# Modulated hybrid block: chunked gated linear attention, gated convolution, and FFN

A Trainium2 kernel in Tile, and a series of changes to it. Each change is traced through the code, then its result is given.

The kernel normalises 512 tokens and 256 context tokens, transposes them into `xsT` and `xcT`, and modulates them into fp32r high and low halves held in `h` and `hc`. A loop over four heads runs chunked gated linear attention in both directions. Gate projections, a convolution branch, the mixing projection, a second norm and a feed-forward layer follow, and most projections use three matmuls per product (`mm3`). Weights stream through four-slot `raw`, `whi` and `wlo` tags, while long-lived tiles sit in `u2` (44 slots) and `ux` (35 slots), and PSUM is divided into three `ps` and five `pg` banks. The conditioning vectors for later stages are built a piece at a time by `ada_tick`, whose results the following call adds in. Tile derives all semaphores from the order in which the code reads and writes tiles.

## The inputs

The reference program's inputs, by name, type and shape:

~~~text
x: float32 [1, 512, 1024]
c: float32 [1, 1024]
ctx: float32 [1, 256, 1024]
c_ctx: float32 [1024]
w_ada: float32 [1, 1024, 6144]
b_ada: float32 [1, 6144]
g_mix: float32 [1, 1024]
w_in: float32 [1, 1024, 8224]
w_dec_up: float32 [1, 2, 16, 512]
b_dec: float32 [1, 2, 512]
g_head: float32 [1, 256]
w_gla_out: float32 [1, 1024, 1024]
w_conv: float32 [1, 3, 1024]
w_conv_out: float32 [1, 1024, 1024]
w_mix_out: float32 [1, 1024, 1024]
g_ffn: float32 [1, 1024]
w_ffn_in: float32 [1, 1024, 5632]
w_ffn_out: float32 [1, 2816, 1024]
g_final: float32 [1024]
~~~

## The kernel

This version passes the check below.

~~~python
from contextlib import ExitStack
import concourse.bass as bass
import concourse.tile as tile
from concourse import mybir
from concourse._compat import with_exitstack
from concourse.masks import make_identity
F32 = mybir.dt.float32
F32R = mybir.dt.float32r
BF16 = mybir.dt.bfloat16
U8 = mybir.dt.uint8
AF = mybir.ActivationFunctionType
ALU = mybir.AluOpType
PSUM = bass.MemoryType.PSUM
P = 128
D = 1024
KT = D // P
T = 512
TC = 256
NT = T // P
NC_ = TC // P
H = 4
HV = 256
CH = 64
DFF = 2816
FT = DFF // P
EPS = 1e-6
INV_TAU = 1.0 / 16.0
QSCALE = 128.0 ** -0.5
CQ, CK, CV, CG, CD = 0, 512, 1024, 2048, 3072
CCB, CCC, CCH, CGA, CGB = 3104, 4128, 5152, 6176, 7200
R_GM, R_GF, R_BA, R_GH, R_BD, R_WC, R_N = 0, 8, 16, 64, 66, 74, 98
@with_exitstack
def hybrid_block(ctx: ExitStack, tc: tile.TileContext, x, c, ctxt, c_ctx, w_ada, b_ada, g_mix, w_in,
                 w_dec_up, b_dec, g_head, w_gla_out, w_conv, w_conv_out, w_mix_out, g_ffn,
                 w_ffn_in, w_ffn_out, g_final, out):
    nc = tc.nc
    x, ctxt, out = x[0], ctxt[0], out[0]
    w_ada, w_in, w_gla_out, w_conv_out, w_mix_out = (w[0] for w in (w_ada, w_in, w_gla_out, w_conv_out, w_mix_out))
    w_ffn_in, w_ffn_out = w_ffn_in[0], w_ffn_out[0]
    cst = ctx.enter_context(tc.tile_pool(name="cst", bufs=1))
    wp = ctx.enter_context(tc.tile_pool(name="wp", bufs=3))
    up = ctx.enter_context(tc.tile_pool(name="up", bufs=1))
    sm = ctx.enter_context(tc.tile_pool(name="sm", bufs=4))
    ps = ctx.enter_context(tc.tile_pool(name="ps", bufs=8, space=PSUM))
    NU = 44
    NX = 35
    def u2(name, dt=F32, shape=(P, 512)):
        return up.tile(list(shape), dt, tag="u2", name=name, bufs=NU)
    def ux(name, dt=F32, shape=(P, 512)):
        return ep.tile(list(shape), dt, tag="ux", name=name, bufs=NX)
    def bank(name, shape=(P, 512)):
        return ps.tile(list(shape), F32, tag="ps", name=name, bufs=3)
    def gbank(name, shape=(P, 512)):
        return ps.tile(list(shape), F32, tag="pg", name=name, bufs=5)
    def f32(ap):
        return ap.bitcast(F32)
    def split(src, hi, lo):
        nc.scalar.copy(hi, src)
        nc.vector.tensor_sub(lo, src, f32(hi))
    def raw_unit(src, name):
        a, b = src.shape[0] // P, src.shape[1]
        r = wp.tile([P, a, b], F32, tag="raw", name=f"r_{name}", bufs=4)
        nc.sync.dma_start(r, src.rearrange("(a p) b -> p a b", p=P))
        return r
    def split_raw(r, name):
        shp = list(r.shape)
        hi = wp.tile(shp, F32R, tag="whi", name=f"h_{name}", bufs=4)
        lo = wp.tile(shp, F32R, tag="wlo", name=f"l_{name}", bufs=4)
        split(r, hi, lo)
        return hi, lo
    class Slab:
        def __init__(self, w, c0, n, name, k0=0, k1=KT):
            per = 1024 // n
            self.u = []
            for k in range(k0, k1, per):
                e = min(k + per, k1)
                hl = split_raw(raw_unit(w[k * P:e * P, c0:c0 + n], f"{name}_{k}"), f"{name}_{k}")
                self.u += [(hl, i) for i in range(e - k)]
            self.k0 = k0
        def at(self, k, cs):
            (hi, lo), i = self.u[k - self.k0]
            return hi[:, i, cs], lo[:, i, cs]
    def mm3(o, a, b, start, stop):
        nc.tensor.matmul(o, a[0], b[0], start=start, stop=False)
        nc.tensor.matmul(o, a[0], b[1], start=False, stop=False)
        nc.tensor.matmul(o, a[1], b[0], start=False, stop=stop)
    def rstd_of(ss, n, width, name):
        r = sm.tile([P, n], F32, tag=f"rs{n}", name=f"rs_{name}")
        nc.scalar.activation(r, ss, AF.Sqrt, bias=eps, scale=1.0 / width)
        nc.vector.reciprocal(r, r)
        return r
    c_rows = cst.tile([16, P], F32, name="c_rows")
    nc.sync.dma_start(c_rows[0:8, :], c.rearrange("o (r f) -> (o r) f", f=P))
    nc.sync.dma_start(c_rows[8:16, :], c_ctx.rearrange("(r f) -> r f", f=P))
    w_ada_v = w_ada[:, :2 * D].rearrange("(q a p) (s f) -> q p a s f", q=2, p=P, s=2)
    def ada_load(f):
        us = []
        for q in range(2):
            u = wp.tile([P, 4, 2, P], F32, tag="raw", name=f"r_wa{f}_{q}", bufs=4)
            for s_ in range(2):
                nc.sync.dma_start(u[:, :, s_, :], w_ada_v[q][:, :, s_, f * P:(f + 1) * P])
            us.append(u)
        return us
    wa = {0: ada_load(0)}
    ident = cst.tile([P, P], F32, name="ident")
    make_identity(nc, ident)
    eps = cst.tile([P, 1], F32, name="eps")
    nc.vector.memset(eps, EPS)
    ones = cst.tile([P, P], F32, name="ones")
    nc.vector.memset(ones, 1.0)
    cps = bank("cps")
    nc.tensor.transpose(cps[:, :16], c_rows, ident[:16, :16])
    c2 = cst.tile([P, 16], F32, name="c2")
    nc.scalar.activation(c2, cps[:, :16], AF.Silu)
    c2v = c2.rearrange("p (s k) -> p k s", s=2)
    vrow = u2("vrow")
    vec = cst.tile([P, R_N], F32, name="vec")
    nbdec = cst.tile([P, 2 * H], F32, name="nbdec")
    def small_vectors():
        for r0, src in ((R_GM, g_mix), (R_GF, g_ffn), (R_BA, b_ada), (R_GH, g_head)):
            n = src.shape[1] // P
            nc.sync.dma_start(vrow[r0:r0 + n, :P], src.rearrange("o (r f) -> (o r) f", f=P))
        nc.sync.dma_start(vrow[R_BD:R_BD + 8, :P], b_dec[0].rearrange("d (r f) -> (d r) f", f=P))
        nc.sync.dma_start(vrow[R_WC:R_WC + 24, :P], w_conv[0].rearrange("d (r f) -> (d r) f", f=P))
        vps = bank("vps")
        nc.tensor.transpose(vps[:, :R_N], vrow[:R_N, :P], ident[:R_N, :R_N])
        nc.vector.tensor_copy(vec, vps[:, :R_N])
        nc.vector.tensor_scalar_mul(nbdec, vec[:, R_BD:R_BD + 2 * H], -1.0)
    hp = tc.alloc_tile_pool(name="hp", bufs=1)
    xsT = hp.tile([P, KT, T], F32, name="xsT")
    xcT = hp.tile([P, KT, TC], F32, name="xcT")
    def tokens(i):
        src, dst, j = (x, xsT, i) if i < NT else (ctxt, xcT, i - NT)
        xt = hp.tile([P, D], F32, tag="xt", name=f"xt{i}", bufs=4)
        nc.sync.dma_start(xt, src[j * P:(j + 1) * P, :])
        junk = hp.tile([P, D], F32, tag="jk", name=f"junk{i}", bufs=1)
        ss = sm.tile([P, 1], F32, tag="ss", name=f"ss{i}")
        nc.scalar.activation(junk, xt, AF.Square, accum_out=ss)
        r = rstd_of(ss, 1, D, f"x{i}")
        nc.vector.tensor_scalar_mul(xt, xt, r)
        for hh_ in range(2):
            tp = gbank(f"xtp{i}_{hh_}", (P, 4, P))
            for k in range(4):
                nc.tensor.transpose(tp[:, k, :], xt[:, (hh_ * 4 + k) * P:(hh_ * 4 + k + 1) * P], ident)
            if hh_ == 0:
                nc.scalar.copy(dst[:, :4, j * P:(j + 1) * P], tp)
            else:
                nc.vector.tensor_copy(dst[:, 4:, j * P:(j + 1) * P], tp)
    modT = cst.tile([P, KT, 2, 2], F32, name="modT")
    gs = cst.tile([P, KT, 2], F32, name="gs")
    rows = {}
    def ada_rows(f):
        rows[f] = gbank(f"ada{f}")
        for q in range(2):
            for k in range(4):
                nc.tensor.matmul(rows[f][0:2, :256], c2v[:, q * 4 + k, :], wa[f][q][:, k].rearrange("p s f -> p (s f)"),
                                 start=(q + k == 0), stop=(q == 1 and k == 3))
    h, hc = [], []
    def modulate(f):
        rsb = sm.tile([2, 256], F32, tag="adar", name=f"adar{f}", bufs=2)
        nc.vector.tensor_copy(rsb, rows[f][0:2, :256])
        cp = gbank(f"adac{f}")
        for s_ in range(2):
            nc.tensor.transpose(cp[:, 2 * s_:2 * s_ + 2], rsb[:, s_ * P:(s_ + 1) * P], ident[0:2, 0:2])
        nc.vector.tensor_tensor(modT[:, f], cp[:, 0:4].rearrange("p (s c) -> p s c", s=2),
                                vec[:, R_BA + f:R_BA + f + KT + 1:KT].unsqueeze(2).broadcast_to([P, 2, 2]), ALU.add)
        nc.vector.scalar_tensor_tensor(gs[:, f, :], modT[:, f, 1, :], 1.0,
                                       vec[:, R_GM + f:R_GM + f + 1].broadcast_to([P, 2]), ALU.add, ALU.mult)
        for src, dst, j in ((xcT, hc, 1), (xsT, h, 0)):
            if j:
                t = u2(f"hc{f}", F32R, (P, 2, TC))
                hi, lo = t[:, 0, :], t[:, 1, :]
            else:
                hi, lo = u2(f"hh{f}", F32R), u2(f"hl{f}", F32R)
            g_, sh = gs[:, f, j:j + 1], modT[:, f, 0, j:j + 1]
            nc.scalar.activation(hi, src[:, f, :], AF.Identity, scale=g_, bias=sh)
            nc.vector.tensor_scalar(src[:, f, :], src[:, f, :], g_, sh, ALU.mult, ALU.add)
            nc.vector.tensor_sub(lo, src[:, f, :], f32(hi))
            dst.append((hi, lo))
    tokens(0)
    wa[1] = ada_load(1)
    ada_rows(0)
    for i in range(1, NT):
        tokens(i)
    ada_rows(1)
    small_vectors()
    for f in range(2, KT):
        wa[f] = ada_load(f)
        if f == 2:
            for i in range(NC_):
                tokens(NT + i)
        ada_rows(f)
        modulate(f - 2)
    modulate(KT - 2)
    modulate(KT - 1)
    hp.release()
    smask = cst.tile([P, TC + T], BF16, name="smask")
    nc.vector.memset(smask, 1.0)
    nc.vector.memset(smask.rearrange("p (n c) -> p n c", c=CH)[:, :, 0:1], 0.0)
    zeros = cst.tile([P, T], BF16, name="zeros")
    nc.vector.memset(zeros, 0.0)
    masks = []
    for d in range(2):
        m = u2(f"m{d}")
        s = 1 if d == 0 else -1
        nc.gpsimd.memset(m, 1.0)
        nc.gpsimd.affine_select(out=m[:, :P], in_=m[:, :P], compare_op=ALU.is_ge, fill=0.0, base=0,
                                pattern=[[s, P]], channel_multiplier=-s)
        mk = cst.tile([P, NT, P], U8, name=f"mask{d}")
        for s_ in range(NT):
            nc.vector.tensor_copy(mk[:, s_, :], m[:, :P])
        masks.append(mk)
    def proj(slab, j, name, rhs=None, lo=0, n=T, o=None):
        rhs = rhs or h
        o = bank(name) if o is None else o
        for k in range(KT):
            mm3(o[:, lo:lo + n], slab.at(k, slice(j * P, (j + 1) * P)),
                (rhs[k][0][:, lo:lo + n], rhs[k][1][:, lo:lo + n]), k == 0, k == KT - 1)
        return o
    wdu = cst.tile([P, 512], F32R, name="wdu")
    wraw = u2("wraw")
    whi_ = u2("wdhi", F32R)
    for d in range(2):
        for r in range(4):
            nc.sync.dma_start(wraw[d * 64 + r * 16:d * 64 + r * 16 + 16, :], w_dec_up[0, d])
    nc.vector.tensor_copy(whi_, wraw)
    for d in range(2):
        a = d * 64
        nc.vector.tensor_copy(wdu[a:a + 32, :], f32(whi_)[a:a + 32, :])
        nc.vector.tensor_sub(wdu[a + 32:a + 64, :], wraw[a + 32:a + 64, :], f32(whi_)[a + 32:a + 64, :])
    ddT = cst.tile([P, TC + T], F32R, name="ddT")
    gp = tc.alloc_tile_pool(name="gp", bufs=1)
    og = []
    def g3(name, bufs, dt=F32, tag="g3"):
        return gp.tile([P, TC + T], dt, tag=tag, name=name, bufs=bufs)
    TP = []
    for d in range(2):
        t = gp.tile([P, NT, P], F32, name=f"TP{d}")
        nc.vector.memset(t, 0.0)
        TP.append(t)
    for hd in range(H):
        n = HV + 32 if hd == 0 else HV
        units = []
        per = 1024 // n
        for k in range(0, KT, per):
            e = min(k + per, KT)
            r = wp.tile([P, e - k, n], F32, tag="raw", name=f"r_v{hd}_{k}", bufs=4)
            nc.sync.dma_start(r[:, :, :HV], w_in[k * P:e * P, CV + hd * HV:CV + (hd + 1) * HV].rearrange("(a p) b -> p a b", p=P))
            if hd == 0:
                nc.sync.dma_start(r[:, :, HV:], w_in[k * P:e * P, CD:CD + 32].rearrange("(a p) b -> p a b", p=P))
            hi, lo = split_raw(r, f"v{hd}_{k}")
            units += [(hi[:, i, :], lo[:, i, :]) for i in range(e - k)]
        v = []
        for i in range(NC_ + NT):
            o = bank(f"v{hd}_{i}")
            for k in range(KT):
                a = hc[k] if i < NC_ else h[k]
                j = (i if i < NC_ else i - NC_) * P
                a = (a[0][:, j:j + P], a[1][:, j:j + P])
                mm3(o[:, :n], a, units[k], k == 0, k == KT - 1)
            t = gp.tile([P, HV], F32, tag="v", name=f"v{hd}_{i}", bufs=12)
            nc.scalar.copy(t, o[:, :HV])
            v.append(t)
            if hd == 0:
                st = gp.tile([P, 2, 2, 2, 16], F32, tag="st", name=f"st{i}", bufs=2)
                ddr = o[:, HV:HV + 32].rearrange("p (d r) -> p d r", d=2)
                ddh = gp.tile([P, 2, 16], F32R, tag="ddh", name=f"ddh{i}", bufs=2)
                nc.vector.tensor_copy(ddh, ddr)
                for m in range(2):
                    nc.vector.tensor_copy(st[:, :, m, 0, :], f32(ddh))
                    nc.vector.tensor_sub(st[:, :, m, 1, :], ddr, f32(ddh))
                tp = bank(f"ddt{i}")
                nc.tensor.transpose(tp[:, :P], st.rearrange("p a b c d -> p (a b c d)"), ident)
                nc.vector.tensor_copy(ddT[:, i * P:(i + 1) * P], tp[:, :P])
        r = []
        for q in range(2):
            t = wp.tile([P, 4, 256], F32, tag="raw", name=f"r_kq{hd}_{q}", bufs=4)
            nc.sync.dma_start(t[:, :, 0:P], w_in[q * 512:(q + 1) * 512, CK + hd * P:CK + (hd + 1) * P].rearrange("(a p) b -> p a b", p=P))
            nc.sync.dma_start(t[:, :, P:], w_in[q * 512:(q + 1) * 512, CQ + hd * P:CQ + (hd + 1) * P].rearrange("(a p) b -> p a b", p=P))
            r.append(split_raw(t, f"kq{hd}_{q}"))
        kq = Slab.__new__(Slab)
        kq.u, kq.k0 = [(r[k // 4], k % 4) for k in range(KT)], 0
        kT = g3(f"kT{hd}", 2, tag="kT")
        o = proj(kq, 0, f"kc{hd}", rhs=hc, n=TC)
        nc.scalar.copy(kT[:, :TC], o[:, :TC])
        o = proj(kq, 0, f"kl{hd}")
        nc.scalar.copy(kT[:, TC:], o)
        o = proj(kq, 1, f"q{hd}")
        qT = gp.tile([P, T], F32, tag="qT", name=f"qT{hd}", bufs=2)
        nc.vector.tensor_scalar_mul(qT, o, QSCALE)
        oacc = []
        for i in range(2):
            oacc.append(gbank(f"o{hd}{i}", (P, 2, HV)))
            nc.tensor.matmul(oacc[i].rearrange("p s c -> p (s c)"), zeros[:, :P], zeros, start=True, stop=False)
        t1s, las = [], []
        for d in range(2):
            bd = vec[:, R_BD + d * H + hd:R_BD + d * H + hd + 1]
            nbd = nbdec[:, d * H + hd:d * H + hd + 1]
            t1, la = g3(f"t1_{hd}{d}", 4), g3(f"la_{hd}{d}", 4)
            for (o0, n_) in ((0, TC), (TC, T)):
                z = gbank(f"z{hd}{d}{o0}")
                nc.tensor.matmul(z[:, :n_], wdu[d * 64:(d + 1) * 64, hd * P:(hd + 1) * P], ddT[d * 64:(d + 1) * 64, o0:o0 + n_],
                                 start=True, stop=True)
                nc.scalar.activation(t1[:, o0:o0 + n_], z[:, :n_], AF.Abs, bias=bd)
                nc.scalar.activation(la[:, o0:o0 + n_], z[:, :n_], AF.Relu, bias=nbd, scale=-1.0)
            nc.scalar.activation(t1, t1, AF.Exp, scale=-1.0)
            t1s.append(t1)
            las.append(la)
        for d in range(2):
            nc.scalar.activation(t1s[d], t1s[d], AF.Ln, bias=1.0)
            nc.vector.tensor_add(las[d], las[d], t1s[d])
        for d in range(2):
            la = las[d]
            b = g3(f"b_{hd}{d}", 4)
            if d == 0:
                nc.vector.tensor_tensor_scan(b, smask, la, 0.0, ALU.mult, ALU.add)
                mid, last = CH // 2 - 1, CH - 1
                first_half, second_half = 0, 1
            else:
                nc.vector.tensor_tensor_scan(b[:, ::-1], smask, la[:, ::-1], 0.0, ALU.mult, ALU.add)
                mid, last = CH // 2, 0
                first_half, second_half = 1, 0
            bc = b.rearrange("p (n c) -> p n c", c=CH)
            NCH = (TC + T) // CH
            NLC = T // CH
            lat = bc[:, TC // CH:, :]
            X1 = gp.tile([P, NLC, CH], F32, tag="g2", name=f"X1_{hd}{d}", bufs=6)
            nc.vector.tensor_tensor(X1, lat, lat[:, :, mid:mid + 1].broadcast_to([P, NLC, CH]), ALU.subtract)
            k2 = g3(f"k2_{hd}{d}", 4)
            k2c = k2.rearrange("p (n c) -> p n c", c=CH)
            nc.vector.tensor_tensor(k2c, bc, bc[:, :, last:last + 1].broadcast_to([P, NCH, CH]), ALU.subtract)
            q1 = gp.tile([P, T], F32, tag="g2", name=f"q1_{hd}{d}", bufs=6)
            k1 = gp.tile([P, T], F32, tag="g2", name=f"k1_{hd}{d}", bufs=6)
            q2 = gp.tile([P, T], F32, tag="g2", name=f"q2_{hd}{d}", bufs=6)
            X1f = X1.rearrange("p n c -> p (n c)")
            nc.scalar.activation(q1, X1f, AF.Exp, scale=-INV_TAU)
            nc.scalar.activation(k1, X1f, AF.Exp, scale=INV_TAU)
            nc.scalar.activation(q2, b[:, TC:], AF.Exp, scale=-INV_TAU)
            nc.scalar.activation(k2, k2, AF.Exp, scale=INV_TAU)
            ed = sm.tile([P, NCH], F32, tag="ed", name=f"ed{hd}{d}")
            nc.scalar.activation(ed, bc[:, :, last], AF.Exp, scale=-INV_TAU)
            nc.vector.tensor_mul(q1, q1, qT)
            nc.vector.tensor_mul(k1, k1, kT[:, TC:])
            nc.vector.tensor_mul(q2, q2, qT)
            nc.vector.tensor_mul(k2, k2, kT)
            F = gbank(f"F{hd}{d}", (P, NT, P))
            nc.tensor.matmul(F.rearrange("p s c -> p (s c)"), zeros[:, :P], zeros, start=True, stop=True)
            HC = CH // 2
            for s_ in range(NT):
                for c_ in range(2):
                    for hf in range(2):
                        ko = c_ * CH + hf * HC
                        q0, q1_ = (c_ * CH, (c_ + 1) * CH) if hf == first_half else (ko, ko + HC)
                        nc.tensor.matmul(F[ko:ko + HC, s_, q0:q1_], k1[:, s_ * P + ko:s_ * P + ko + HC],
                                         q1[:, s_ * P + q0:s_ * P + q1_], start=True, stop=True)
                ko, qo = first_half * CH, second_half * CH
                nc.tensor.matmul(F[ko:ko + CH, s_, qo:qo + CH], k2[:, TC + s_ * P + ko:TC + s_ * P + ko + CH],
                                 q2[:, s_ * P + qo:s_ * P + qo + CH], start=True, stop=True)
            nc.vector.copy_predicated(TP[d], masks[d], F)
            ed2 = ed.rearrange("p (s a) -> p s a", a=2)
            NS = NCH // 2
            q2p = q2.rearrange("p (s a c) -> p s a c", a=2, c=CH)
            k2p = k2.rearrange("p (s a c) -> p s a c", a=2, c=CH)
            nc.vector.tensor_tensor(q2p[:, :, second_half, :], q2p[:, :, second_half, :],
                                    ed2[:, NC_:, first_half:first_half + 1].broadcast_to([P, NT, CH]), ALU.mult)
            nc.vector.tensor_tensor(k2p[:, :, first_half, :], k2p[:, :, first_half, :],
                                    ed2[:, :, second_half:second_half + 1].broadcast_to([P, NS, CH]), ALU.mult)
            dec = sm.tile([P, NS], F32, tag="dec", name=f"dec{hd}{d}")
            nc.vector.tensor_tensor(dec, ed2[:, :, 0], ed2[:, :, 1], ALU.mult)
            order = list(range(NS)) if d == 0 else [1, 0] + list(range(NS - 1, NC_ - 1, -1))
            S = None
            for idx, s_ in enumerate(order):
                if s_ >= NC_:
                    i = s_ - NC_
                    nc.tensor.matmul(oacc[i // 2][:, i % 2, :], q2[:, i * P:(i + 1) * P], S, start=False, stop=False)
                if idx == NS - 1:
                    break
                tp = gbank(f"kt{hd}{d}{s_}")
                nc.tensor.transpose(tp[:, :P], k2[:, s_ * P:(s_ + 1) * P], ident)
                kt = gp.tile([P, P], F32, tag="kt", name=f"kt{hd}{d}{s_}", bufs=4)
                nc.scalar.copy(kt, tp[:, :P])
                kv = gbank(f"kv{hd}{d}{s_}")
                nc.tensor.matmul(kv[:, :HV], kt, v[s_], start=True, stop=True)
                Sn = gp.tile([P, HV], F32, tag="S", name=f"S{hd}{d}{s_}", bufs=4)
                if S is None:
                    nc.vector.tensor_copy(Sn, kv[:, :HV])
                else:
                    nc.vector.scalar_tensor_tensor(Sn, S, dec[:, s_:s_ + 1], kv[:, :HV], ALU.mult, ALU.add)
                S = Sn
        pf = gp.tile([P, T], F32, tag="g2", name=f"pf{hd}", bufs=6)
        nc.vector.tensor_add(pf, TP[0].rearrange("p s c -> p (s c)"), TP[1].rearrange("p s c -> p (s c)"))
        ss = sm.tile([P, NT], F32, tag="sso", name=f"sso{hd}")
        ops = []
        for s_ in range(NT):
            o = oacc[s_ // 2][:, s_ % 2, :]
            sl = slice(s_ * P, (s_ + 1) * P)
            nc.tensor.matmul(o, pf[:, sl], v[NC_ + s_], start=False, stop=s_ % 2 == 1)
            ops.append(o)
        for s_ in range(NT):
            junk = gp.tile([P, HV], F32, tag="junk", name=f"ju{hd}{s_}")
            nc.scalar.activation(junk, ops[s_], AF.Square, accum_out=ss[:, s_:s_ + 1])
        r = rstd_of(ss, NT, HV, f"o{hd}")
        ot = [gbank(f"ot{hd}{j}") for j in range(2)]
        for s_ in range(NT):
            on = gp.tile([P, HV], F32, tag="on", name=f"on{hd}{s_}", bufs=2)
            nc.scalar.mul(on, ops[s_], r[:, s_:s_ + 1])
            for j in range(2):
                nc.tensor.transpose(ot[j][:, s_ * P:(s_ + 1) * P], on[:, j * P:(j + 1) * P], ident)
        for j in range(2):
            t = u2(f"og{hd}{j}")
            nc.vector.tensor_scalar_mul(t, ot[j], vec[:, R_GH + j:R_GH + j + 1])
            og.append(t)
    for hd in range(H):
        sl_ = Slab(w_in, CG + hd * HV, HV, f"g{hd}")
        for j in range(2):
            o = proj(sl_, j, f"g{hd}_{j}")
            t = u2(f"sg{hd}_{j}")
            nc.scalar.activation(t, o, AF.Silu)
            nc.vector.tensor_mul(og[2 * hd + j], og[2 * hd + j], t)
    mg = []
    for pr in range(KT // 2):
        sl_ = Slab(w_in, CGB + pr * 256, 256, f"gb{pr}")
        for j in range(2):
            o = proj(sl_, j, f"gb{pr}{j}")
            t = u2(f"m{pr}{j}")
            nc.scalar.activation(t, o, AF.Sigmoid)
            mg.append(t)
    gp.release()
    ep = ctx.enter_context(tc.tile_pool(name="ep", bufs=1))
    mod2 = cst.tile([P, 16], F32, name="mod2")
    gates = {}
    ada_todo = [(2, q) for q in range(4)] + [(3, q) for q in range(4)] + [(4, q) for q in range(4)] + [(5, q) for q in range(4)]
    ada_open = []
    def ada_tick():
        for m, q, acc in ada_open:
            o = gbank(f"ad{m}{q}")
            if m in (2, 5):
                nc.tensor.matmul(o[:, :256], ones, acc, start=True, stop=True)
                g_ = gates[m][q // 2][:, (q % 2) * 256:(q % 2 + 1) * 256]
                nc.vector.tensor_add(g_, g_, o[:, :256])
            else:
                for j in range(2):
                    nc.tensor.matmul(o[:, 2 * j:2 * j + 2], acc[:, j * P:(j + 1) * P], ones[:, 0:2], start=True, stop=True)
                c_ = (m - 3) * KT + 2 * q
                nc.vector.tensor_tensor(mod2[:, c_:c_ + 2], o[:, 0:4].rearrange("p (f s) -> p f s", s=2)[:, :, 0],
                                        vec[:, R_BA + 24 + c_:R_BA + 24 + c_ + 2], ALU.add)
        ada_open.clear()
        if not ada_todo:
            return
        m, q = ada_todo.pop(0)
        if m in (2, 5) and q == 0:
            gates[m] = [u2(f"gt{m}{i}") for i in range(2)]
            for i in range(2):
                nc.sync.dma_start(gates[m][i], b_ada[0, m * D + i * 512:m * D + (i + 1) * 512].partition_broadcast(P))
        acc = u2(f"acc{m}{q}", F32, (P, 256))
        for z in range(2):
            c0 = m * D + q * 256
            w_ = raw_unit(w_ada[z * 512:(z + 1) * 512, c0:c0 + 256], f"wa{m}{q}_{z}")
            for k in range(4):
                ck = c2[:, z * 4 + k:z * 4 + k + 1]
                if z + k == 0:
                    nc.vector.tensor_scalar_mul(acc, w_[:, k, :], ck)
                else:
                    nc.vector.scalar_tensor_tensor(acc, w_[:, k, :], ck, acc, ALU.mult, ALU.add)
        ada_open.append((m, q, acc))
    ROWS, GW = T // CH, 64
    cu = []
    for pr in range(KT // 2):
        ada_tick()
        sl_ = Slab(w_in, CCC + pr * 256, 256, f"cc{pr}")
        ccs = []
        for j in range(2):
            o = proj(sl_, j, f"cc{pr}{j}")
            t = ux(f"cc{pr}{j}")
            nc.scalar.copy(t, o)
            ccs.append(t)
        ada_tick()
        sl_ = Slab(w_in, CCH + pr * 256, 256, f"ch{pr}")
        ucs = []
        for j in range(2):
            ct = 2 * pr + j
            o = proj(sl_, j, f"ch{pr}{j}")
            t = ux(f"u{ct}", F32, (P, ROWS, GW))
            nc.vector.tensor_mul(t, o.rearrange("p (r w) -> p r w", w=GW), ccs[j].rearrange("p (r w) -> p r w", w=GW))
            uc = ux(f"uc{ct}", F32, (P, ROWS, GW))
            w_ = [vec[:, R_WC + i * KT + ct:R_WC + i * KT + ct + 1] for i in range(3)]
            nc.vector.tensor_scalar_mul(uc, t, w_[1])
            nc.vector.scalar_tensor_tensor(uc[:, :, 1:], t[:, :, :GW - 1], w_[0], uc[:, :, 1:], ALU.mult, ALU.add)
            nc.vector.scalar_tensor_tensor(uc[:, :, :GW - 1], t[:, :, 1:], w_[2], uc[:, :, :GW - 1], ALU.mult, ALU.add)
            ucs.append(uc)
        ada_tick()
        sl_ = Slab(w_in, CCB + pr * 256, 256, f"cb{pr}")
        for j in range(2):
            o = proj(sl_, j, f"cb{pr}{j}")
            t = ux(f"cbu{pr}{j}")
            nc.vector.tensor_mul(t, o, ucs[j].rearrange("p r w -> p (r w)"))
            hi, lo = ux(f"cuh{pr}{j}", F32R), ux(f"cul{pr}{j}", F32R)
            split(t, hi, lo)
            cu.append((hi, lo))
    for pr in range(KT // 2):
        ada_tick()
        sl_ = Slab(w_conv_out, pr * 256, 256, f"co{pr}")
        for j in range(2):
            o = proj(sl_, j, f"yc{pr}{j}", rhs=cu)
            nc.vector.tensor_mul(mg[2 * pr + j], o, mg[2 * pr + j])
    oghl = []
    for i, t in enumerate(og):
        hi, lo = ux(f"ogh{i}", F32R), ux(f"ogl{i}", F32R)
        split(t, hi, lo)
        oghl.append((hi, lo))
    me = []
    for pr in range(KT // 2):
        ada_tick()
        sl_ = Slab(w_in, CGA + pr * 256, 256, f"ga{pr}")
        sa = []
        for j in range(2):
            o = proj(sl_, j, f"ga{pr}{j}")
            t = ux(f"sa{pr}{j}")
            nc.scalar.activation(t, o, AF.Sigmoid)
            sa.append(t)
        sl_ = Slab(w_gla_out, pr * 256, 256, f"go{pr}")
        for j in range(2):
            i = 2 * pr + j
            o = proj(sl_, j, f"yg{pr}{j}", rhs=oghl)
            t = ux(f"yg{pr}{j}")
            nc.vector.tensor_mul(t, o, sa[j])
            nc.vector.tensor_add(t, t, mg[i])
            hi, lo = ux(f"meh{i}", F32R), ux(f"mel{i}", F32R)
            split(t, hi, lo)
            me.append((hi, lo))
    gs2 = cst.tile([P, KT], F32, name="gs2")
    nc.vector.scalar_tensor_tensor(gs2, mod2[:, KT:], 1.0, vec[:, R_GF:R_GF + KT], ALU.add, ALU.mult)
    x1 = []
    for t in range(NT):
        xt = [u2(f"x1_{t}{i}") for i in range(2)]
        for i in range(2):
            nc.sync.dma_start(xt[i], x[t * P:(t + 1) * P, i * 512:(i + 1) * 512])
        x1.append(xt)
    sso = cst.tile([P, NT, 2], F32, name="ssm")
    h2 = [(u2(f"h2h{k}", F32R), u2(f"h2l{k}", F32R)) for k in range(KT)]
    def norm2(t):
        ss = sm.tile([P, 1], F32, tag="ss", name=f"s2_{t}")
        nc.vector.tensor_add(ss, sso[:, t, 0:1], sso[:, t, 1:2])
        r = rstd_of(ss, 1, D, f"f{t}")
        dg = sm.tile([P, P], F32, tag="dg", name=f"dg{t}", bufs=2)
        nc.vector.tensor_scalar_mul(dg, ident, r)
        for q in range(2):
            tp = gbank(f"x1t{t}{q}", (P, 4, P))
            for k in range(4):
                nc.tensor.matmul(tp[:, k, :], x1[t][q][:, k * P:(k + 1) * P], dg, start=True, stop=True)
            tmp = u2(f"h2t{t}{q}", F32, (P, 4, P))
            for k in range(4):
                kk = 4 * q + k
                g_, sh = gs2[:, kk:kk + 1], mod2[:, kk:kk + 1]
                hi, lo = (a[:, t * P:(t + 1) * P] for a in h2[kk])
                nc.scalar.activation(hi, tp[:, k, :], AF.Identity, scale=g_, bias=sh)
                nc.vector.tensor_scalar(tmp[:, k, :], tp[:, k, :], g_, sh, ALU.mult, ALU.add)
                nc.vector.tensor_sub(lo, tmp[:, k, :], f32(hi))
    for ch in range(2):
        sl_ = Slab(w_mix_out, ch * 512, 512, f"mx{ch}")
        for t in range(NT):
            o = bank(f"mx{ch}{t}")
            for k in range(KT):
                mm3(o, tuple(a[:, t * P:(t + 1) * P] for a in me[k]), sl_.at(k, slice(0, 512)), k == 0, k == KT - 1)
            tmp = u2(f"mt{ch}{t}")
            nc.vector.tensor_mul(tmp, o, gates[2][ch])
            nc.vector.tensor_add(x1[t][ch], x1[t][ch], tmp)
            nc.scalar.activation(tmp, x1[t][ch], AF.Square, accum_out=sso[:, t, ch:ch + 1])
            if ch == 1:
                norm2(t)
    act = []
    for pr in range(FT // 2):
        fa = Slab(w_ffn_in, pr * 256, 256, f"fa{pr}")
        fb = Slab(w_ffn_in, DFF + pr * 256, 256, f"fb{pr}")
        todo = [(fa, 0), (fa, 1), (fb, 0), (fb, 1)]
        if pr == 0:
            obs = [gbank(f"f{pr}{i}") for i in range(4)]
            for c0 in (0, 256):
                for (sl_, j), o in zip(todo, obs):
                    proj(sl_, j, "", rhs=h2, lo=c0, n=256, o=o)
        else:
            obs = [proj(sl_, j, f"f{pr}{i}", rhs=h2) for i, (sl_, j) in enumerate(todo)]
        for j in range(2):
            sil = u2(f"sil{pr}{j}")
            nc.scalar.activation(sil, obs[j], AF.Silu)
            nc.vector.tensor_mul(sil, sil, obs[2 + j])
            mk = ux if len(act) < 15 else u2
            hi, lo = mk(f"ah{pr}{j}", F32R), mk(f"al{pr}{j}", F32R)
            split(sil, hi, lo)
            act.append((hi, lo))
    gfb = [u2(f"gfb{i}") for i in range(2)]
    for i in range(2):
        nc.sync.dma_start(gfb[i], g_final[i * 512:(i + 1) * 512].partition_broadcast(P))
    sso = cst.tile([P, NT, 2], F32, name="ssf")
    KL = 16
    for ch in range(2):
        sl_ = Slab(w_ffn_out, ch * 512, 512, f"fo{ch}", 0, FT)
        obs = [(gbank if (t + ch) % 2 else bank)(f"fo{ch}{t}") for t in range(NT)]
        steps = [(k, t) for k in range(KL) for t in range(NT)] + [(k, t) for t in range(NT) for k in range(KL, FT)]
        for k, t in steps:
            mm3(obs[t], tuple(a[:, t * P:(t + 1) * P] for a in act[k]), sl_.at(k, slice(0, 512)), k == 0, k == FT - 1)
        for t in range(NT):
            tmp = u2(f"ft{ch}{t}")
            nc.vector.tensor_mul(tmp, obs[t], gates[5][ch])
            nc.vector.tensor_add(x1[t][ch], x1[t][ch], tmp)
            nc.scalar.activation(tmp, x1[t][ch], AF.Square, accum_out=sso[:, t, ch:ch + 1])
            if ch == 1:
                ss = sm.tile([P, 1], F32, tag="ss", name=f"sf{t}")
                nc.vector.tensor_add(ss, sso[:, t, 0:1], sso[:, t, 1:2])
                r = rstd_of(ss, 1, D, f"fin{t}")
                for i in range(2):
                    nc.vector.scalar_tensor_tensor(x1[t][i], x1[t][i], r, gfb[i], ALU.mult, ALU.mult)
                    nc.sync.dma_start(out[t * P:(t + 1) * P, i * 512:(i + 1) * 512], x1[t][i])
_INS = ["x", "c", "ctx", "c_ctx", "w_ada", "b_ada", "g_mix", "w_in", "w_dec_up", "b_dec", "g_head", "w_gla_out",
        "w_conv", "w_conv_out", "w_mix_out", "g_ffn", "w_ffn_in", "w_ffn_out", "g_final"]
_OUTS = [((1, 512, 1024), "float32")]
def kernel(**inputs):
    import numpy as _np
    import concourse.bacc as _bacc
    import concourse.tile as _tile
    from concourse import mybir as _mybir
    from concourse.bass_utils import run_bass_kernel_spmd as _run
    nc = _bacc.Bacc("TRN2", target_bir_lowering=False, num_devices=1, dynamic_dma_scratch_size=1024)
    arrays, args = {}, []
    for name in _INS:
        a = _np.ascontiguousarray(inputs[name])
        arrays[f"in_{name}_dram"] = a
        args.append(nc.dram_tensor(f"in_{name}_dram", a.shape, _mybir.dt.from_np(a.dtype), kind="ExternalInput").ap())
    for i, (shape, dtype) in enumerate(_OUTS):
        dt = _mybir.dt.from_np(_np.dtype(dtype))
        args.append(nc.dram_tensor(f"out_{i}_dram", shape, dt, kind="ExternalOutput").ap())
    with _tile.TileContext(nc) as tc:
        hybrid_block(tc, *args)
    r = _run(nc, [arrays], core_ids=[0])
    return r.results[0]["out_0_dram"]
~~~

## The check

Each version is built for the chip and then run in the instruction-level simulator with its race detector on. The run must end, and the outputs must be finite and agree with the reference within bounds. A version can fail by a data race (a PSUM bank conflict among them), a semaphore race, a deadlock, NaN or inf, wrong values, a read of memory that it has not written, or a refusal by the build. The simulator fills memory that was never written with NaN and refuses most reads of bytes that still belong to an earlier tile. Tile gives a tile its slot at its first write; tiles of one tag take their slots in the order in which the code first writes them, while other ready work may be reordered; a deadlock over slots is found when the kernel is built.

## Change 1, to the kernel above

~~~diff
--- before.py
+++ after.py
@@ -186,9 +186,8 @@
     small_vectors()
     for f in range(2, KT):
         wa[f] = ada_load(f)
-        if f == 2:
-            for i in range(NC_):
-                tokens(NT + i)
+        if f < 2 + NC_:
+            tokens(NT + f - 2)
         ada_rows(f)
         modulate(f - 2)
     modulate(KT - 2)
~~~

The change issues the two context `tokens` calls one per iteration, at `f == 2` and `f == 3`, instead of both at `f == 2`. Two things are to be checked: whether all `TC` columns of `xcT[:, f, :]` are written before `modulate(f)` reads them, and whether the five `pg` banks suffice while the `rows` banks wait for their `modulate` calls.

`tokens(NT + j)` writes `dst[:, :4, j * P:(j + 1) * P]` and the matching `4:` half, which is 128 columns of `xcT`. Iteration `f == 2` now issues only `tokens(4)`, covering columns 0 to 127, then `ada_rows(2)` and `modulate(0)`. In `modulate(0)` the first pair is `xcT` and `hc`, and `nc.scalar.activation(hi, src[:, f, :], AF.Identity, scale=g_, bias=sh)` reads all 256 columns of `xcT[:, 0, :]`.

Columns 128 to 255 come from `tokens(5)`, which stands in iteration `f == 3`, after that read. Tile takes dependencies from code order, so it holds the later write behind the read and never the reverse. The activation reads 128 columns that nothing has written. On a chip the read would take whatever those bytes held, so `hc[0]` could not be relied on there either.

The banks are no obstacle: `rows[0]`, `rows[1]`, two `xtp` banks and `rows[2]` make five. Before `adac0` is first written, copies standing above it free both `xtp` banks and, through `rsb`, `rows[0]`. The unwritten half of `xcT` decides.

Verdict: it reads memory that it has not written, or goes out of bounds.

Result: the version read memory that it had not written, or went out of bounds.

~~~text
RuntimeError: Attempt to read data for sbuf tensor xcT_99 (id: 17) accessed memory that's partially uninitialized
~~~

## Change 2, to the kernel above

~~~diff
--- before.py
+++ after.py
@@ -166,12 +166,8 @@
                                 vec[:, R_BA + f:R_BA + f + KT + 1:KT].unsqueeze(2).broadcast_to([P, 2, 2]), ALU.add)
         nc.vector.scalar_tensor_tensor(gs[:, f, :], modT[:, f, 1, :], 1.0,
                                        vec[:, R_GM + f:R_GM + f + 1].broadcast_to([P, 2]), ALU.add, ALU.mult)
-        for src, dst, j in ((xcT, hc, 1), (xsT, h, 0)):
-            if j:
-                t = u2(f"hc{f}", F32R, (P, 2, TC))
-                hi, lo = t[:, 0, :], t[:, 1, :]
-            else:
-                hi, lo = u2(f"hh{f}", F32R), u2(f"hl{f}", F32R)
+        for src, dst, j, shp in ((xcT, hc, 1, TC), (xsT, h, 0, T)):
+            hi, lo = u2(f"h{j}h{f}", F32R, (P, shp)), u2(f"h{j}l{f}", F32R, (P, shp))
             g_, sh = gs[:, f, j:j + 1], modT[:, f, 0, j:j + 1]
             nc.scalar.activation(hi, src[:, f, :], AF.Identity, scale=g_, bias=sh)
             nc.vector.tensor_scalar(src[:, f, :], src[:, f, :], g_, sh, ALU.mult, ALU.add)
~~~

The change replaces the single `hc` tile, which held `hi` and `lo` side by side, with two separate `u2` tiles of `TC` columns, allocated by the same line as the `h` pair. Two things are to be checked: whether the `NU` slots of tag `u2` cover all tiles live together through the head loop, and whether every reader of `hc` indexes the new tiles within their shape.

Each `modulate` call now first writes four `u2` tiles, `h1h`, `h1l`, `h0h` and `h0l`, so eight calls hold 32. `vrow`, `m0`, `m1`, `wraw` and `wdhi` are released after `vec`, `masks` and `wdu` have been built, ahead of the head loop. The loop adds two `og` tiles per head, eight in all, so 32 + 8 = 40 long-lived tiles stand against `NU = 44`. The last readers of `hc` are the `v` and `kc` matmuls of head 3, above the `sg` and `mg` tiles. From there the count is 16 for `h`, 8 for `og` and up to 8 for `mg`, plus each passing `sg`, and the later stages hold the same `u2` tiles as before the change. A slot is 2 KiB, the largest tile's size, so a 1 KiB context tile adds no bytes to pool `up`.

`hi` gets all 256 columns from the activation and `lo` all 256 from `tensor_sub`. The `v` loop slices `a[0][:, j:j + P]` with `j` 0 or 128 for the context, ending at column 255. `proj` with `rhs=hc, n=TC` takes columns 0 to 255. Every index stays inside the `[P, 256]` shape.

Verdict: it passes the check.

Result: the version passed the check.

## Change 3, on top of change 2

~~~diff
--- before.py
+++ after.py
@@ -182,9 +182,8 @@
     small_vectors()
     for f in range(2, KT):
         wa[f] = ada_load(f)
-        if f == 2:
-            for i in range(NC_):
-                tokens(NT + i)
+        if f < 2 + NC_:
+            tokens(NT + f - 2)
         ada_rows(f)
         modulate(f - 2)
     modulate(KT - 2)
~~~

The change spreads the two context `tokens` calls over the iterations `f == 2` and `f == 3`, one in each, ahead of `ada_rows(f)` and `modulate(f - 2)`. Two things are to be checked: whether the `pg` banks can be granted in the new order of first writes, and whether both column halves of `xcT[:, f, :]` are written before `modulate(f)` reads that slice.

At `f == 2` the held `pg` banks are `rows[0]` and `rows[1]`. `tokens(4)` takes two for `xtp4_0` and `xtp4_1`, and `ada_rows(2)` the fifth. `adac0` comes next in first-write order; by then the `xtp4` banks have been copied out and `rows[0]` has been copied into `rsb`, by lines above it. Iteration `f == 3` repeats this with `rows[1]`, `rows[2]`, two `xtp5` banks and `rows[3]`. Every grant waits only on earlier lines, so no circle forms.

The halves of `xcT` are written by different calls: `tokens(4)` fills columns 0 to 127 and `tokens(5)` columns 128 to 255. `modulate(0)` runs in iteration `f == 2`, after `tokens(4)` alone. Its tuple `(xcT, hc, 1, TC)` makes the activation into `hi` read `src[:, f, :]`, which is `xcT[:, 0, 0:256]`.

`tokens(5)` follows in iteration `f == 3`. Tile orders by the code, so the read of columns 128 to 255 precedes their first write, and it meets unwritten memory. A chip would take whatever those bytes held into `hc[0]`.

Verdict: it reads memory that it has not written, or goes out of bounds.

Result: the version read memory that it had not written, or went out of bounds.

~~~text
RuntimeError: Attempt to read data for sbuf tensor xcT_99 (id: 17) accessed memory that's partially uninitialized
~~~
